# A change to a kernel

A Trainium2 kernel in raw Bass. Each change is traced through the code before it is run; then its result is given, and at the end why.

## The inputs

From the reference program:

~~~python
D_MODEL = 1024
BATCH = 1
SEQ = 512
DEPTH = 2
DEC_BATCH = 8
DEC_SEQ = 1
PAST_LEN = 1024
PAGE_SIZE = 128
DN_HEADS = 4
DN_DK = 128
DN_DV = 128
DN_CONV = 4
DN_CHUNK = 64
DA_HEADS = 4
DA_DH = 64
DA_DV = 2 * DA_DH
FFN_DIM = ((8 * D_MODEL // 3 + 127) // 128) * 128
PLE_DIM = 256
Q_BLOCK = 128
RMS_EPS = 1e-6
DN_QK = DN_HEADS * DN_DK
DN_V = DN_HEADS * DN_DV
DN_CONV_CH = 2 * DN_QK + DN_V
DA_QK = DA_HEADS * 2 * DA_DH
DA_V = DA_HEADS * DA_DV
IN_WIDTHS = (DN_CONV_CH, DN_V, DN_HEADS, DN_HEADS, DA_QK, DA_QK, DA_V, D_MODEL, D_MODEL)
D_IN = DN_CONV_CH + DN_V + 2 * DN_HEADS + 2 * DA_QK + DA_V + 2 * D_MODEL
kernel_name = "hybrid_deltanet_diffattn_macaron_step"
~~~

The reference program's inputs, by name, type and shape:

~~~text
x_prompt: float32 [1, 512, 1024]
x_sample: float32 [8, 1, 1024]
cache_k: float32 [2, 80, 128, 4, 128]
cache_v: float32 [2, 80, 128, 4, 128]
state_delta: float32 [2, 8, 4, 128, 128]
state_conv: float32 [2, 8, 3, 1536]
page_table: int32 [8, 8]
p_prompt: float32 [2, 1, 512, 256]
p_sample: float32 [2, 8, 1, 256]
norm_ffn1: float32 [2, 1024]
ffn1_w1: float32 [2, 1024, 2816]
ffn1_w3: float32 [2, 1024, 2816]
ffn1_w2: float32 [2, 2816, 1024]
norm_mix: float32 [2, 1024]
w_in: float32 [2, 1024, 5640]
dn_conv_w: float32 [2, 4, 1536]
dn_a_log: float32 [2, 4]
dn_dt_bias: float32 [2, 4]
dn_norm: float32 [2, 128]
da_lambda_q1: float32 [2, 64]
da_lambda_k1: float32 [2, 64]
da_lambda_q2: float32 [2, 64]
da_lambda_k2: float32 [2, 64]
da_norm: float32 [2, 128]
w_a: float32 [2, 512, 1024]
w_b: float32 [2, 512, 1024]
w_o: float32 [2, 1024, 1024]
norm_ffn2: float32 [2, 1024]
ffn2_w1: float32 [2, 1024, 2816]
ffn2_w3: float32 [2, 1024, 2816]
ffn2_w2: float32 [2, 2816, 1024]
norm_ple: float32 [2, 1024]
w_ple_gate: float32 [2, 1024, 1024]
w_ple: float32 [2, 256, 1024]
norm_final: float32 [1024]
~~~

## The kernel

This version passes the check below. Parts that the changes do not touch are left out, as marked.

~~~python
import math
from contextlib import ExitStack
import numpy as np
import concourse.bass as bass
from concourse import mybir
ALU = mybir.AluOpType
ACT = mybir.ActivationFunctionType
AXX = mybir.AxisListType.X
F32 = mybir.dt.float32
R32 = mybir.dt.float32r
I32 = mybir.dt.int32
P = 128
# ... lines 13 to 15 left out
NSEQ = 8
T = SEQ + NSEQ
HT = T // 2
DEPTH = 2
H = 4
# ... lines 21 to 52 left out
M_SEL = M_MAP + 2
M_HM = M_SEL + NSEQ * H
M_SM = M_HM + H
NCM = M_SM + 4
# ... lines 57 to 69 left out
def mixer_constants():
# ... lines 71 to 81 left out
    for l in range(LV):
        c[:, M_ML + CH * l:M_ML + CH * (l + 1)] = (x >> (l + 1) == r >> (l + 1)) & (x >> l & 1 == 1) & (r >> l & 1 == 0)
    c[:, M_I64:M_I64 + CH] = r == x
    d = np.arange(SEQ)[None, :] - (SEQ - P)
    c[:, M_DIST:M_DIST + SEQ] = np.where(d <= i, d - i, NEG)
    for h in range(H):
        slope = 2.0 ** (-8.0 * (h + 1) / H) / SCALE
        for m in range(2):
            for q in range(NSEQ):
                row = 32 * h + NSEQ * m + q
                c[row, M_BIAS:M_BIAS + PAST] = -slope * (PAST - np.arange(PAST))
                c[row, M_CMAT + q * H + h] = 1.0
                c[row, M_OWN + q] = 1.0
                c[row, M_MAP + m] = 1.0
    for g in range(4):
        for q in range(NSEQ):
            for h in range(H):
# ... lines 99 to 106 stand in the diff
        self.sem, self.steps, self.iters, self.bias, self.count = sem, steps, iters, bias, 0
    def at(self, step, layer, i=0):
        n = len(self.steps)
        return layer * (self.iters * n) + i * n + (self.bias + self.steps.index(step) + 1)
    def on(self, step, layer):
        self.count = self.count + 1
        assert self.at(step, layer) == self.bias + self.count, (step, layer, self.count)
        return self.sem
    def begin(self, layer, i=0):
        n = len(self.steps)
        return layer * (self.iters * n) + i * n + self.bias
def hybrid_trunk(nc, A, O):
    ctx = ExitStack()
    with ctx:
        base = [(nc.sbuf_base + 31) // 32 * 32]
        def at(name, shape, dt, offset):
            return nc.alloc_sbuf_tensor_at(name, shape, dt, offset=offset)
# ... lines 124 to 128 left out
            def sb(self, name, shape, dt=F32):
                t = at(name, shape, dt, self.at)
                self.at += size(shape)
                return t
        top = Region(base[0])
        sb = top.sb
        X = sb("X", [P, KD, T])
        h_at = top.at
        Hh = sb("Hh", [P, KD, T], R32)
        Hl = sb("Hl", [P, KD, T], R32)
# ... lines 139 to 142 left out
        whi = sb("whi", [P, 2, 2048], R32)
        wlo_at = top.at
        wlo = sb("wlo", [P, 2, 2048], R32)
# ... lines 146 to 155 left out
        PTl = at("PTl", [P, 2, T], R32, top.at - size([P, 2, T]))
# ... lines 157 to 160 left out
        PTh = at("PTh", [P, 2, T], R32, top.at - size([P, 2, T]))
        g_at = top.at
        Gh = sb("Gh", [P, KF, T], R32)
        Gl = sb("Gl", [P, KF, T], R32)
        assert top.at <= nc.sbuf_usable_end, (top.at, nc.sbuf_usable_end)
        end = nc.sbuf_usable_end
        mix = Region(g_at)
        U = mix.sb("U", [P, NU, T])
        cm_at = mix.at
        CM = mix.sb("CM", [P, NCM])
# ... lines 171 to 184 left out
        dv, qk, bk = (mix.sb(n, [P, NSEQ, H]) for n in ("dv", "qk", "bk"))
        ucol, ocol = mix.sb("ucol", [P, 4, H]), mix.sb("ocol", [P, 4, H])
# ... lines 187 to 189 left out
        Cm, Co = mix.sb("Cm", [P, NSEQ * H]), mix.sb("Co", [P, NSEQ * H])
        po, aq = mix.sb("po", [P, NSEQ, H]), mix.sb("aq", [P, H, NSEQ])
        mx, nm, sm, rc = (mix.sb(n, [P, 2, 2]) for n in ("mx", "nm", "sm", "rc"))
        rawtail = mix.sb("rawtail", [P, NCONV, 11])
        scr_at = mix.at
        s0 = Region(scr_at)
        wba = s0.sb("wba", [P, KD, 32])
        wbg = s0.sb("wbg", [P, KD, 32])
        BA = s0.sb("BA", [P, T])
        assert s0.at <= scr_at + 16384, s0.at - scr_at
        s1 = Region(scr_at + 16384)
        scin = s1.sb("scin", [P, NCONV, 24])
        csam = s1.sb("csam", [P, NCONV, NSEQ])
        ctmp = s1.sb("ctmp", [P, NCONV, NSEQ])
        G2 = [P, 2, SEQ]
        d = Region(scr_at)
# ... lines 206 to 211 stand in the diff
        x0 = Region(raw_at)
        st1 = x0.sb("st1", [P, 4, SEQ])
        Tm, W = x0.sb("Tm", G2), x0.sb("W", G2)
        sc = at("sc", [P, 2, 2, SEQ], F32, raw_at + 8192)
        hr = Region(h_at)
        Ke, Kd, Vt = (hr.sb(n, [P, 4, SEQ]) for n in ("Ke", "Kd", "Vt"))
        st0 = at("st0", [P, 4, SEQ], F32, hr.at)
        S, Sd, vn = hr.sb("S", [P, 2, H, P]), hr.sb("Sd", [P, H, P]), hr.sb("vn", [P, 2, 2 * P])
        srow = hr.sb("srow", [P, P])
        assert hr.at <= raw_at
        aT = at("aT", [P, 4, SEQ], F32, pt_at)
        assert tmp_at + size([P, 2, T]) >= pt_at + 8192
        st = (st0, st1)
        Lx, Lb = (at(n, [P, SEQ], F32, tmp_at + 2048 * m) for m, n in enumerate(("Lx", "Lb")))
        Zx, Eb = (at(n, [P, SEQ], F32, tb_at + 2048 * m) for m, n in enumerate(("Zx", "Eb")))
        Es = at("Es", [P, PAST], F32, tmp_at)
        Osb = at("Osb", [P, SEQ], F32, scr_at + 13312)
        bias = [at(f"bias{n}", [P, SEQ], F32, o) for n, o in enumerate((h_at + 2 * T * 4, scr_at + 13312))]
# ... lines 230 to 237 stand in the diff
        Mh = at("Mh", [P, KD, T], R32, g_at + 8 * T * 4)
        sg = at("sg", [P, 2, KD, T], F32, cm_at)
        Ml = at("Ml", [P, KD, T], R32, cm_at)
        assert cm_at + 2 * KD * T * 4 <= end
        z = Region(g_at)
        lrow = z.sb("lrow", [P, 8 * HD])
        lpr = z.sb("lpr", [P, 4 * HD])
        lsum = z.sb("lsum", [P, 4])
        pg = at("pg", [P, 2, 2, T], F32, g_at)
        pu = at("pu", [P, KD, T], F32, g_at + 4 * T * 4)
        yr = Region(g_at)
        yT = yr.sb("yT", [P, KD, T])
        ps = ctx.enter_context(nc.psum_tensor("ps", [P, 8, 512], F32))
        ident = CC[:, C_ID:C_ID + P]
        ones = CC[:, C_ONE:C_ONE + P]
        eps = CC[:, C_EPS:C_EPS + 1]
# ... lines 254 to 286 left out
        def track(name, steps, iters=1, bias=0):
            return Track(sem(name), steps.split(), iters, bias)
# ... lines 289 to 305 left out
        t_pe = track("t_pe", "ba tok gcum sab")
        t_dve = track("t_dve", "csam ba bt ax g kdx sexp sab")
        t_act = track("t_act", "csam w beta softplus decays asam")
        l_act = track("l_act", "sq0 sq1 rt0 rt1", 4)
        l_pe = track("l_pe", "sum0 sum1", 4)
        l_dve = track("l_dve", "n0 n1", 4)
        def per(steps, *of):
            return " ".join(f"{n}{g}" for g in of for n in steps.split())
        lv = " ".join(f"w{l}0 w{l}1 t{l}0 u{l}0 t{l}1 u{l}1" for l in levels[:-1])
        d_pe = track("d_pe", "e0 qk0 x00 x01 kt0 vt0 kt1 vt1 e1 qk1 x10 kt2 vt2 x11 kt3 vt3 u00 t00 u01 t01 "
                     + lv + " w50 w51 u50 u51 kc0 kc1 vn0 ds0 " + " ".join(f"vn{n} c{n - 1}" + (f" o{n // 2 - 1}" if n % 2 == 0 else "") + f" ds{n}" for n in range(1, 8)) + " c7 o3")
        d_dve = track("d_dve", "z0 lb0 at0 nt0 qd00 z1 qd01 ke0 kd0 ke1 kd1 lb1 at1 nt1 qd10 qd11 ke2 kd2 ke3 kd3 t00 t01 "
                      + " ".join(f"t{l}0 t{l}1" for l in levels[:-1]) + " kc0 kc1 " + " ".join(f"vn{n} s{n} sd{n}" for n in range(7)) + " vn7 s7")
        d_act = track("d_act", "l0 x00 x01 vt0 vt1 l1 x10 x11 vt2 vt3 u00 u01 "
                      + " ".join(f"w{l}0 w{l}1 u{l}0 u{l}1" for l in levels) + " " + " ".join(f"c{2 * p} c{2 * p + 1} o{p}" for p in range(4)))
        d_pool = track("d_pool", " ".join(f"m{l}0 m{l}1" for l in range(LV)))
        s_pe = track("s_pe", " ".join(f"q{b} r{b} t{b} o{b}0 o{b}1 o{b}2 o{b}3" for b in range(2)))
        s_dve = track("s_dve", "cols " + " ".join(f"z{b} q{b} u{b} x{b} m{b} o{b}0 o{b}1 o{b}2 o{b}3" for b in range(2)))
        s_pool = track("s_pool", "a0 a1")
        q_pe = track("q_pe", "k0 k1 own " + " ".join(f"k{j}" for j in range(2, 16)) + " p " + " ".join(f"v{j}" for j in range(16)) + " so")
        q_dve = track("q_dve", "qz own k0 max c pz o")
        q_act = track("q_act", "exp os")
        q_pool = track("q_pool", "qz pz")
        NI = 4 * H
        def item(i):
# ... lines 331 to 338 stand in the diff
        n_act = track("n_act", " ".join(f"rt{k - 1} sq{k} yh{k - 1}" if k else "sq0" for k in range(8)) + " rt7 yh7")
        n_pe = track("n_pe", " ".join(f"sum{k}" for k in range(8)))
        n_dve = track("n_dve", " ".join(f"y{k} yl{k}" for k in range(8)))
        g_act = track("g_act", " ".join(f"s{n}" for n in range(8)) + " h0 h1 h2 h3")
        g_dve = track("g_dve", "m0 l0 m1 l1 m2 l2 m3 l3")
        p_act = track("p_act", "hi")
        p_dve = track("p_dve", "lo")
        e_act = track("e_act", "s", 4)
        e_dve = track("e_dve", "x", 4)
        block = ctx.enter_context(nc.Block())
        def page_index(sp_, n):
            return sp_.value_load(pages[0:1, n:n + 1], min_val=0, max_val=A["cache_v"].shape[1] - 1)
        def cache_pages(sp_, cache, L, t, known):
            s, half = (t % NSEQ, t // NSEQ) if t < 16 else ((t - 16) // 2, t % 2)
            for g in range(4):
                n = s * NPAGE + half * 4 + g
                pg = known[n] if n in known else page_index(sp_, n)
# ... lines 356 to 360 left out
        def _(sp_):
# ... lines 362 to 381 left out
            def state_store(L, b):
                sp_.wait_ge(s_dve.sem, s_dve.at(f"o{b}3", L))
# ... lines 384 to 396 left out
            for L in range(DEPTH):
# ... lines 398 to 400 left out
                sp_.dma_start(CM[:, :], A["const_mix"]).then_inc(cm_load, 16)
# ... lines 402 to 439 left out
                sp_.wait_ge(d_dve.sem, d_dve.at("s7", L))
# ... lines 441 to 443 left out
                sp_.wait_ge(a_pe.sem, a_pe.at("at33", L))
                load(L, B_GATE + 1, 1, A["w_gate"][L, 1])
                sp_.wait_ge(a_pe.sem, a_pe.at("out3", L))
# ... lines 447 to 470 left out
        def eq(x):
            return x.unsqueeze(2).broadcast_to([x.shape[0], x.shape[1], P])
        def heads(x):
            return x.unsqueeze(1).broadcast_to([P, H, P])
# ... lines 475 to 484 left out
        def col4(x):
            return x.unsqueeze(2).broadcast_to([x.shape[0], x.shape[1], P])
        def grid(x):
            return x.rearrange("p (x a c) -> p a x c", x=4, a=2)
        def rows(o):
            return CM[:, o:o + CH].unsqueeze(1).broadcast_to([P, 2 * H, CH])
        def flat(x):
            return x.rearrange("p (a c) -> p a c", c=CH)
        def inner(x):
            return x.rearrange("p t h -> p (t h)").unsqueeze(2).broadcast_to([P, 2 * H, CH])
# ... lines 495 to 497 left out
        def _(pe):
# ... lines 499 to 585 left out
            def tr(out, in_, rows=P):
                return nc.tensor.transpose(out, in_, CC[0:rows, C_ID:C_ID + rows])
# ... lines 588 to 590 left out
            for L in range(DEPTH):
# ... lines 592 to 621 left out
                nc.tensor.matmul(ps[0:NSEQ, 6, 64:72], BA[:, SEQ:T], CC[:, C_FOLD:C_FOLD + 2 * H], start=True, stop=True
                                 ).then_inc(t_pe.on("tok", L), 1)
# ... lines 624 to 631 left out
                nc.tensor.matmul(ps[:, 7, 0:16], CM[:, M_UP:M_UP + P], gv, start=True, stop=True)
                nc.tensor.matmul(ps[:, 7, 16:32], CM[:, M_BD:M_BD + P], gv, start=True, stop=True)
                for b in range(2):
                    last = nc.tensor.matmul(ps[:, 7, 32 + 16 * b:48 + 16 * b], CM[:, M_HALF + P * b:M_HALF + P * (b + 1)], gv,
# ... lines 636 to 644 left out
                def decay(G):
                    pe.wait_ge(d_dve.sem, d_dve.at(f"z{G}", L))
# ... lines 647 to 650 left out
                    nc.tensor.matmul(ps[:, 4, :], CM[:, M_GT:M_GT + P], Zx[:, :], start=True, stop=True).then_inc(d_pe.on(f"e{G}", L), 1)
                def grams(G):
                    if G:
                        pe.wait_ge(d_dve.sem, d_dve.at("nt0", L))
# ... lines 655 to 663 left out
                def expand(G, b):
# ... lines 665 to 669 left out
                    nc.tensor.matmul(ps[:, 7, :], CM[:, M_HALF + P * b:M_HALF + P * (b + 1)], Zx[:, :], start=True, stop=True
                                     ).then_inc(d_pe.on(f"x{G}{b}", L), 1)
                def tokens(p):
# ... lines 673 to 675 left out
                    else:
                        pe.wait_ge(d_dve.sem, d_dve.at(f"kd{p - 2}", L))
                        pe.wait_ge(d_act.sem, d_act.at(f"vt{p - 2}", L))
                    for v in range(2):
# ... lines 680 to 683 left out
                        last.then_inc(d_pe.on(f"vt{p}" if v else f"kt{p}", L), 1)
# ... lines 685 to 691 left out
                def invert_first(G):
                    pe.wait_ge(d_pool.sem, d_pool.at(f"m0{G}", L))
                    if G:
                        pe.wait_ge(d_dve.sem, d_dve.at("kd3", L))
                        pe.wait_ge(d_act.sem, d_act.at("vt2", L))
                    else:
                        pe.wait_ge(d_act.sem, d_act.at("x11", L))
                        pe.wait_ge(d_dve.sem, d_dve.at("nt1", L))
# ... lines 700 to 702 left out
                    cells(TB[G], n0, lambda r, c: CM[r, M_I64:M_I64 + CH], None, False).then_inc(d_pe.on(f"t0{G}", L), 1)
                def invert_low(l, G):
                    pe.wait_ge(d_pool.sem, d_pool.at(f"m{l}{G}", L))
                    pe.wait_ge(d_dve.sem, d_dve.at(f"t{l - 1}{G}", L))
# ... lines 707 to 723 left out
                def state_read(b):
                    pe.wait_ge(st_load[b], L * 16 + 16)
                    pe.wait_ge(s_dve.sem, s_dve.at(f"z{b}", L))
                    if b:
                        pe.wait_ge(s_dve.sem, s_dve.at("o03", L))
                    else:
                        pe.wait_ge(d_act.sem, d_act.at("vt3", L))
                    for s in range(4):
                        for h in range(H):
                            o = P * s + 32 * h
                            last = nc.tensor.matmul(ps[32 * h:32 * h + 32, 3, 384:512], dqz[:, o:o + 32], st[b][:, s, h * P:(h + 1) * P],
                                                    start=s == 0, stop=s == 3)
                    last.then_inc(s_pe.on(f"q{b}", L), 1)
                def state_back(b):
                    pe.wait_ge(s_dve.sem, s_dve.at(f"q{b}", L))
                    last = tr(ps[:, 3, 384:512], srow[:, :])
                    if b == 0:
                        last = nc.tensor.matmul(ps[:, 3, 32:64], ones, qk[:, :, :].rearrange("p s h -> p (s h)"), start=True, stop=True)
# ... lines 742 to 749 stand in the diff
                                     ).then_inc(s_pe.on(f"o{b}{s}", L), 1)
                def own_score():
                    pe.wait_ge(q_dve.sem, q_dve.at("qz", L))
                    pe.wait_ge(d_act.sem, d_act.at("vt3", L))
                    for h in range(H):
                        last = nc.tensor.matmul(ps[32 * h:32 * h + 32, 3, 320:320 + NSEQ], qa[:, h, :], U[:, U_K + h, SEQ:T], start=True, stop=True)
                    last.then_inc(q_pe.on("own", L), 1)
                def key(t):
                    s, half = t % NSEQ, t // NSEQ
                    cache_ready(pe, L, t)
                    if s == 0 and half:
                        pe.wait_ge(q_dve.sem, q_dve.at("k0", L))
                    elif s == 0:
                        pe.wait_ge(q_dve.sem, q_dve.at("qz", L))
                        pe.wait_ge(d_dve.sem, d_dve.at("nt1", L))
                    for h in range(H):
# ... lines 766 to 769 left out
                def probs():
                    pe.wait_ge(q_dve.sem, q_dve.at("c", L))
                    pe.wait_ge(d_dve.sem, d_dve.at("kc0", L))
# ... lines 773 to 775 left out
                def value(j):
                    s, half = j // 2, j % 2
                    cache_ready(pe, L, 16 + j)
                    if j == 0:
                        pe.wait_ge(q_dve.sem, q_dve.at("pz", L))
                        pe.wait_ge(s_dve.sem, s_dve.at("o13", L))
# ... lines 782 to 785 left out
                def sample_out():
                    pe.wait_ge(q_act.sem, q_act.at("os", L))
                    for h in range(H):
                        last = nc.tensor.matmul(ps[:, 3, h * NSEQ:(h + 1) * NSEQ], Osb[:, h * P:(h + 1) * P],
                                                CM[:, M_SEL + h * NSEQ:M_SEL + (h + 1) * NSEQ], start=True, stop=True)
                    last.then_inc(q_pe.on("so", L), 1)
                def att_tok(h):
# ... lines 793 to 796 left out
                    for t in range(4):
                        last = tr(ps[:, 6, t * P:(t + 1) * P], U[:, U_V + h, t * P:(t + 1) * P])
                    last.then_inc(a_pe.on(f"vt{h}", L), 1)
                def att_scores(h, q):
                    n = (q + 1) * P
                    if h or q:
                        pe.wait_ge(a_dve.sem, a_dve.at(f"max{h}{q - 1}" if q else f"max{h - 1}3", L))
                    else:
                        pe.wait_ge(d_dve.sem, d_dve.at("kc0", L))
                    for m in range(2):
                        r = slice(HD * m, HD * (m + 1))
                        last = nc.tensor.matmul(ps[:, 4 + m, 0:n], U[r, U_Q + h, q * P:(q + 1) * P], U[r, U_K + h, 0:n],
                                                start=True, stop=True)
                    last.then_inc(a_pe.on(f"score{h}{q}", L), 1)
                def att_tr(h, q):
                    pe.wait_ge(a_dve.sem, a_dve.at(f"attn{h}{q}", L))
                    pe.wait_ge(a_act.sem, a_act.at(f"at{h}{q - 1}" if q else f"vt{h}", L))
                    for t in range(q + 1):
                        last = tr(ps[:, 6, t * P:(t + 1) * P], sc[:, q % 2, 0, t * P:(t + 1) * P])
                    last.then_inc(a_pe.on(f"at{h}{q}", L), 1)
                def att_out(h):
# ... lines 818 to 822 left out
                    last.then_inc(a_pe.on(f"out{h}", L), 1)
                def scan_new(n):
                    G, x = n // 4, n % 4
                    if n:
                        pe.wait_ge(d_dve.sem, d_dve.at(f"s{n - 1}", L))
                    else:
                        pe.wait_ge(d_dve.sem, d_dve.at("kc1", L))
                        pe.wait_ge(d_act.sem, d_act.at("u51", L))
                    for a in range(2):
                        for h in (2 * a, 2 * a + 1):
                            b = part(h % 2)
                            last = nc.tensor.matmul(ps[b, 0, wide(0, h)], Ui[b, G, cell(x, h)], Vt[b, n // 2, wide(n % 2, h)],
                                                    start=True, stop=n == 0)
                        if n:
                            for h in (2 * a, 2 * a + 1):
                                last = nc.tensor.matmul(ps[part(h % 2), 0, wide(0, h)], U[:, 4 + h, CH * n:CH * (n + 1)],
                                                        S[:, n % 2, turn(h), :], start=False, stop=True)
                    last.then_inc(d_pe.on(f"vn{n}", L), 1)
                def scan_state(n):
                    pe.wait_ge(d_dve.sem, d_dve.at(f"vn{n}", L))
                    if n:
                        pe.wait_ge(d_act.sem, d_act.at(f"c{n - 1}", L))
                    for h in range(H):
                        b = part(h % 2)
                        last = nc.tensor.matmul(ps[:, 1 + h % 2, wide(0, h)], Kd[b, n // 2, wide(n % 2, h)], vn[b, n % 2, wide(0, h)],
                                                start=True, stop=True)
# ... lines 849 to 854 stand in the diff
                        if n:
                            for h in (2 * a, 2 * a + 1):
                                nc.tensor.matmul(out(h), U[:, h, CH * n:CH * (n + 1)], S[:, n % 2, turn(h), :], start=True, stop=False)
                        for h in (2 * a, 2 * a + 1):
                            b = part(h % 2)
                            last = nc.tensor.matmul(out(h), attnT[b, G, cell(x, h)], vn[b, n % 2, wide(0, h)], start=n == 0, stop=True)
                    last.then_inc(d_pe.on(f"c{n}", L), 1)
                def scan_turn(p):
                    pe.wait_ge(d_act.sem, d_act.at(f"c{2 * p + 1}", L))
                    if p:
                        pe.wait_ge(a_act.sem, a_act.at(f"out{p - 1}", L))
                    else:
                        pe.wait_ge(q_dve.sem, q_dve.at("pz", L))
                    for t in range(4):
                        last = tr(ps[:, 7, t * P:(t + 1) * P], Vt[:, 0, t * P:(t + 1) * P])
                    last.then_inc(d_pe.on(f"o{p}", L), 1)
                decay(0)
# ... lines 872 to 912 left out
                    if l == 1:
                        state_outer(0, 1)
                    elif l == 2:
                        state_outer(0, 3)
                    elif l == 3:
                        state_back(1)
                    elif l == 4:
                        state_outer(1, 0)
                    else:
                        state_outer(1, 2)
                    if l < LV - 1:
                        key(3 * l + 3)
                    invert(l, 1)
                kcd(0)
                kcd(1)
                att_tok(0)
# ... lines 929 to 934 stand in the diff
                        att_tr(*divmod(i - 2, 4))
                    if i > 1 and i % 4 == 1:
                        scan_turn(i // 4 - 1)
                    if i < NI:
                        if i % 2:
                            scan_state(i // 2)
                        else:
                            scan_new(i // 2)
                    if i > 1 and i % 2 == 0 and i <= NI:
                        scan_out(i // 2 - 1)
# ... lines 945 to 951 stand in the diff
                sample_out()
                pe.wait_ge(d_dve.sem, d_dve.at("s7", L))
                pe.wait_ge(d_act.sem, d_act.at("o3", L))
                def head_sum(k):
                    pe.wait_ge(n_act.sem, n_act.at(f"sq{k}", L))
                    if k > 1:
                        pe.wait_ge(n_act.sem, n_act.at(f"rt{k - 2}", L))
                    else:
                        pe.wait_ge(a_act.sem, a_act.at("out3", L))
                    for c in range(2):
                        last = nc.tensor.matmul(ps[:, 4 + 2 * (k % 2) + c, 0:HT], ones, tb[:, k % 2, c * HT:(c + 1) * HT],
                                                start=True, stop=True)
                    last.then_inc(n_pe.on(f"sum{k}", L), 1)
                def gate_mid(j):
                    head_sum(j)
                    if j == 0:
# ... lines 968 to 1026 left out
        def split_chunk_dve(dve, L, nj, m, par):
# ... lines 1028 to 1031 left out
            nc.vector.scalar_tensor_tensor(out=col(Hl, m), in0=Xc(m), scalar=gain(L, nj, m), in1=col(Hh, m).bitcast(F32),
                                           op0=ALU.mult, op1=ALU.subtract).then_inc(h_ready, 1)
# ... lines 1034 to 1042 left out
        def _(act):
# ... lines 1044 to 1099 left out
            for L in range(DEPTH):
# ... lines 1101 to 1156 left out
                def decay(G):
                    act.wait_ge(d_pe.sem, d_pe.at(f"e{G}", L))
                    if G:
                        act.wait_ge(d_dve.sem, d_dve.at("nt0", L))
# ... lines 1161 to 1163 left out
                def expand(G, b):
                    act.wait_ge(d_pe.sem, d_pe.at(f"x{G}{b}", L))
                    if G or b:
                        act.wait_ge(d_dve.sem, d_dve.at("qd00" if b and not G else f"qd{G}0" if b else "qd01", L))
                    A_(Eb[:, :], ps[:, 7, :], ACT.Exp).then_inc(d_act.on(f"x{G}{b}", L), 1)
                def values(p):
                    act.wait_ge(d_pe.sem, d_pe.at(f"vt{p}", L))
                    A_(Vt[:, p, :], ps[:, 1 + 2 * (p % 2), :], ACT.Copy).then_inc(d_act.on(f"vt{p}", L), 1)
# ... lines 1172 to 1180 left out
                def att_tok(h):
                    act.wait_ge(a_pe.sem, a_pe.at(f"vt{h}", L))
                    if h > 1:
                        act.wait_ge(a_pe.sem, a_pe.at(f"out{h - 2}", L))
                    A_(vtok[:, h % 2, :], ps[:, 6, :], ACT.Copy).then_inc(a_act.on(f"vt{h}", L), 1)
# ... lines 1186 to 1192 left out
                def att_tr(h, q):
                    act.wait_ge(a_pe.sem, a_pe.at(f"at{h}{q}", L))
                    A_(aT[:, 0:q + 1, q * P:(q + 1) * P], ps[:, 6, 0:(q + 1) * P].rearrange("p (t c) -> p t c", c=P), ACT.Copy
                       ).then_inc(a_act.on(f"at{h}{q}", L), 1)
                def att_out(h):
                    act.wait_ge(a_pe.sem, a_pe.at(f"out{h}", L))
# ... lines 1199 to 1232 left out
                for i in range(NI + 2):
                    if i >= 6 and i % 4 == 2:
                        att_out((i - 6) // 4)
                    if i > 1:
                        att_tr(*divmod(i - 2, 4))
# ... lines 1238 to 1241 left out
                    if i < NI:
                        if i > 1 and i % 4 == 1:
                            att_tok(i // 4)
                        att_exp(*divmod(i, 4))
                        if i in (9, 11, 13):
                            normal((i - 9) // 2)
                    elif i == NI:
# ... lines 1249 to 1259 left out
                act.wait_ge(s_dve.sem, s_dve.at("o13", L))
# ... lines 1261 to 1347 left out
        def _(pool):
            for s_, v in ((split_done, FREE), (block_done, FREE), (evac, FREE), (h_ready, FREE), (gl_done, FREE), (cv_done, 2)):
                pool.sem_inc(s_, v)
            def lo(L, n, p, cols=2048):
                pool.wait_ge(hi_done, L * NB + n + 1)
                nc.gpsimd.tensor_tensor(wlo[:, p, 0:cols], raw[:, p, 0:cols], whi[:, p, 0:cols].bitcast(F32), ALU.subtract
# ... lines 1354 to 1358 left out
            def ffn(L, nb, hid):
                with pool.Fori(0, KF // 2) as i:
                    for p in range(2):
                        pool.wait_ge(gh_done, L * 2 * KF + 2 * i + (hid * KF + p + 1))
                        nc.gpsimd.tensor_tensor(col(Gl, 2 * i + p), tb[:, p, :], col(Gh, 2 * i + p).bitcast(F32), ALU.subtract
                                                ).then_inc(gl_done, 1)
            for L in range(DEPTH):
# ... lines 1366 to 1370 left out
                def mask(l, G):
# ... lines 1372 to 1374 left out
                    else:
                        pool.wait_ge(d_dve.sem, d_dve.at(f"nt{G}", L))
# ... lines 1377 to 1381 left out
                def decay(b):
                    pool.wait_ge(s_dve.sem, s_dve.at(f"x{b}", L))
                    x = st[b][:, :, :].rearrange("p s (h c) -> p (s h) c", h=H)
                    nc.gpsimd.tensor_tensor(x, x, col4(sab[:, 0, 4 * b:4 * b + 4, :].rearrange("p s h -> p (s h)"))
                                            .broadcast_to([P, 4 * H, P]), ALU.mult).then_inc(s_pool.on(f"a{b}", L), 1)
# ... lines 1387 to 1398 left out
                for h in range(H):
                    if h > 1:
                        pool.wait_ge(a_dve.sem, a_dve.at(f"max{h - 2}3", L))
                    elif h == 0:
                        pool.wait_ge(d_dve.sem, d_dve.at("kc1", L))
                    nc.gpsimd.tensor_scalar(bias[h % 2][:, :], CM[:, M_DIST:M_DIST + SEQ], CC[:, C_SLOPE + h:C_SLOPE + h + 1], None, ALU.mult
# ... lines 1405 to 1407 left out
        def _(dve):
            V = nc.vector
            def TT(out, a_, b_, op):
                return V.tensor_tensor(out, a_, b_, op)
            def done(L, n):
                dve.wait_ge(block_done, L * NB + n + (FREE + 1))
            def lo(L, n, p, cols=2048):
                dve.wait_ge(hi_done, L * NB + n + 1)
                TT(wlo[:, p, 0:cols], raw[:, p, 0:cols], whi[:, p, 0:cols].bitcast(F32), ALU.subtract).then_inc(split_done, 1)
# ... lines 1417 to 1421 left out
            def ffn(L, nb, ub, nj, hid):
# ... lines 1423 to 1449 left out
                if hid:
                    dve.wait_ge(p_act.sem, p_act.at("hi", L))
                    TT(PTl[:, :, :], PT[:, :, :], PTh[:, :, :].bitcast(F32), ALU.subtract).then_inc(p_dve.sem, 1)
# ... lines 1453 to 1462 left out
            TT(wlo[:, 0, 0:1024], raw[:, 0, 0:1024], whi[:, 0, 0:1024].bitcast(F32), ALU.subtract).then_inc(first_lo, 1)
            dve.wait_ge(par_load, 16)
            dve.wait_ge(hh_ready, 1)
            V.scalar_tensor_tensor(out=Hl[:, 0, :], in0=X[:, 0, :], scalar=gain(0, 0, 0), in1=Hh[:, 0, :].bitcast(F32),
                                   op0=ALU.mult, op1=ALU.subtract).then_inc(h_ready, 1)
            dve.wait_ge(hi_done, 1)
            TT(wlo[:, 0, 1024:2048], raw[:, 0, 1024:2048], whi[:, 0, 1024:2048].bitcast(F32), ALU.subtract).then_inc(split_done, 1)
# ... lines 1470 to 1482 left out
            TT(bcast[:, 0:2], lsum[:, 0:2], lsum[:, 2:4], ALU.subtract)
            dve.drain()
            TT(bcast[:, 0:2], bcast[:, 0:2], CC[:, C_LI:C_LI + 2], ALU.add)
            for L in range(DEPTH):
# ... lines 1487 to 1521 left out
                def taps(j):
                    o = L * (CONV * NCONV) + j * NCONV
                    return convw[:, o:o + NCONV].unsqueeze(2).broadcast_to([P, NCONV, NSEQ])
# ... lines 1525 to 1548 left out
                dve.wait_ge(t_pe.sem, t_pe.at("tok", L))
# ... lines 1550 to 1572 left out
                TT(kdx[:, :, :], ps[:, 7, 16:32].rearrange("p (c h) -> p c h", h=H), gcs[:, :, :], ALU.subtract
# ... lines 1574 to 1577 left out
                id8 = CC[0:NSEQ, C_ID:C_ID + NSEQ].unsqueeze(2).broadcast_to([NSEQ, NSEQ, H])
                for n, x in enumerate((sp, beta)):
                    last = TT(sexp[:, n, :, :], x[0:NSEQ, 4, :].unsqueeze(1).broadcast_to([NSEQ, NSEQ, H]), id8, ALU.mult)
# ... lines 1581 to 1587 left out
                def spread(G):
# ... lines 1589 to 1591 left out
                    TT(z, inner(g), rows(M_UPC), ALU.mult).then_inc(d_dve.on(f"z{G}", L), 1)
                def decays(G):
# ... lines 1594 to 1596 left out
                    TT(flat(Lb[:, :]), flat(Lx[:, :]), inner(negb[:, 2 * G:2 * G + 2, :]), ALU.mult).then_inc(d_dve.on(f"lb{G}", L), 1)
                    dve.wait_ge(d_pe.sem, d_pe.at(f"qk{G}", L))
                    gram = ps[:, 5:7, :].rearrange("p y (z a c) -> p (y z) a c", a=2, c=CH)
                    TT(flat(attnT[:, G, :]), flat(Lx[:, :]), gram[:, :, 0], ALU.mult).then_inc(d_dve.on(f"at{G}", L), 1)
                    dve.drain()
                    TT(flat(NT[:, G, :]), flat(Lb[:, :]), gram[:, :, 1], ALU.mult).then_inc(d_dve.on(f"nt{G}", L), 1)
                def queries(G, b):
                    dve.wait_ge(d_act.sem, d_act.at(f"x{G}{b}", L))
                    q = U[:, b:4:2, 256 * G:256 * (G + 1)].rearrange("p a (x c) -> p a x c", x=4)
                    TT(q, q, grid(Eb[:, :]), ALU.mult).then_inc(d_dve.on(f"qd{G}{b}", L), 1)
                def keys(p):
                    dve.wait_ge(d_pe.sem, d_pe.at(f"kt{p}", L))
                    k = bank4(2 * (p % 2))
                    TT(Ke[:, p, :].rearrange("p (h c) -> p h c", h=H), k, col4(egn[:, p, :]), ALU.mult).then_inc(d_dve.on(f"ke{p}", L), 1)
                    TT(Kd[:, p, :].rearrange("p (h c) -> p h c", h=H), k, col4(ekd[:, p, :]), ALU.mult).then_inc(d_dve.on(f"kd{p}", L), 1)
                def level(l, G):
                    dve.wait_ge(d_pe.sem, d_pe.at(f"t{l}{G}", L))
                    V.tensor_copy(Tm[:, G, :], ps[:, TB[G], :]).then_inc(d_dve.on(f"t{l}{G}", L), 1)
                def kcd(G):
# ... lines 1616 to 1619 left out
                    last.then_inc(d_dve.on(f"kc{G}", L), 1)
                def state_spread(b):
                    if b == 0:
                        dve.wait_ge(d_pe.sem, d_pe.at("vt3", L))
                        V.memset(dqz[:, :], 0.0)
                        dve.drain()
                    for s in range(4):
                        x = dqz[:, P * s:P * (s + 1)].rearrange("p (h c) -> p h c", c=32)
                        last = V.tensor_copy(x[:, :, 2 * s:2 * s + 2], dq[:, 4 * b + s, :, :])
                    last.then_inc(s_dve.on(f"z{b}", L), 1)
                def state_copy(b):
                    dve.wait_ge(s_pe.sem, s_pe.at(f"q{b}", L))
                    V.tensor_copy(srow[:, :], ps[:, 3, 384:512]).then_inc(s_dve.on(f"q{b}", L), 1)
                def state_new(b):
                    dve.wait_ge(s_pe.sem, s_pe.at(f"r{b}", L))
                    skq = ps[:, 3, 384:512].rearrange("p (h c) -> p h c", c=32)[:, :, 0:8].rearrange("p h (s a) -> p s h a", a=2)
                    a_ = sab[:, 0, 4 * b:4 * b + 4, :]
                    TT(ucol[:, :, :], skq[:, :, :, 0], a_, ALU.mult)
                    TT(ocol[:, :, :], skq[:, :, :, 1], a_, ALU.mult)
# ... lines 1639 to 1654 stand in the diff
                        dve.wait_ge(s_pool.sem, s_pool.at(f"a{b}", L))
                    dve.wait_ge(s_pe.sem, s_pe.at(f"o{b}{s}", L))
                    TT(st[b][:, s, :], st[b][:, s, :], ps[:, 3, :], ALU.add).then_inc(s_dve.on(f"o{b}{s}", L), 1)
                def query_mask():
                    dve.wait_ge(q_pool.sem, q_pool.at("qz", L))
                    v = qz[:, :].rearrange("p (s c) -> p s c", c=129)
                    for m in range(2):
                        r = slice(HD * m, HD * (m + 1))
                        V.tensor_copy(v[r, :, NSEQ * m:NSEQ * m + 97:32], U[r, U_Q:U_Q + H, SEQ:T].rearrange("p h s -> p s h"))
                        last = V.tensor_copy(qa[r, :, NSEQ * m:NSEQ * (m + 1)], U[r, U_Q:U_Q + H, SEQ:T])
                    last.then_inc(q_dve.on("qz", L), 1)
                def own_sum():
                    dve.wait_ge(s_pe.sem, s_pe.at("r0", L))
                    TT(ownx[:, :], CM[:, M_OWN:M_OWN + NSEQ], ps[:, 3, 320:320 + NSEQ], ALU.mult)
                    dve.drain()
                    V.reduce_sum(own[:, :], ownx[:, :], AXX).then_inc(q_dve.on("own", L), 1)
                def scores(half):
                    dve.wait_ge(q_pe.sem, q_pe.at(f"k{8 * half + 7}", L))
                    last = TT(Es[:, half * SEQ:(half + 1) * SEQ], CM[:, M_BIAS + half * SEQ:M_BIAS + (half + 1) * SEQ], ps[:, 6, :], ALU.add)
# ... lines 1674 to 1682 left out
                def coefs():
                    dve.wait_ge(q_act.sem, q_act.at("exp", L))
                    TT(ls[:, :], ls[:, :], eo[:, :], ALU.add)
                    V.scalar_tensor_tensor(out=cf[:, :], in0=CM[:, M_MAP + 1:M_MAP + 2], scalar=nlam[:, 0:1],
                                           in1=CM[:, M_MAP:M_MAP + 1], op0=ALU.mult, op1=ALU.add)
# ... lines 1688 to 1692 left out
                    V.tensor_scalar(Cm[:, :], CM[:, M_CMAT:M_CMAT + NSEQ * H], cf[:, 0:1], None, ALU.mult)
# ... lines 1694 to 1701 left out
                def att_max(h, q):
                    n = (q + 1) * P
                    dve.wait_ge(a_pe.sem, a_pe.at(f"score{h}{q}", L))
                    if q > 1:
                        dve.wait_ge(a_pe.sem, a_pe.at(f"at{h}{q - 2}", L))
                    elif h:
                        dve.wait_ge(a_pe.sem, a_pe.at(f"at{h - 1}{q + 2}", L))
                    if q == 0:
                        dve.wait_ge(a_pool.sem, a_pool.at(f"b{h}", L))
                    for m in range(2):
                        V.tensor_tensor_reduce(out=sc[:, q % 2, m, 0:n], in0=bias[h % 2][:, SEQ - n:SEQ], in1=ps[:, 4 + m, 0:n],
                                               scale=1.0, scalar=NEG, op0=ALU.add, op1=ALU.max, accum_out=mx[:, q % 2, m:m + 1])
                    dve.drain()
                    V.tensor_scalar(nm[:, q % 2, :], mx[:, q % 2, :], -SCALE, None, ALU.mult).then_inc(a_dve.on(f"max{h}{q}", L), 1)
                def att_probs(h, q):
                    n, j = (q + 1) * P, q % 2
                    dve.wait_ge(a_act.sem, a_act.at(f"exp{h}{q}", L))
                    V.reciprocal(rc[:, j, :], sm[:, j, :])
                    dve.drain()
                    TT(rc[:, j, 1:2], rc[:, j, 1:2], nlam[:, :], ALU.mult)
                    V.tensor_scalar(sc[:, j, 0, 0:n], sc[:, j, 0, 0:n], rc[:, j, 0:1], None, ALU.mult)
                    dve.drain()
                    V.scalar_tensor_tensor(out=sc[:, j, 0, 0:n], in0=sc[:, j, 1, 0:n], scalar=rc[:, j, 1:2], in1=sc[:, j, 0, 0:n],
                                           op0=ALU.mult, op1=ALU.add).then_inc(a_dve.on(f"attn{h}{q}", L), 1)
                def scan_new(n):
                    dve.wait_ge(d_pe.sem, d_pe.at(f"vn{n}", L))
                    b = beta[:, n // 2, 2 * (n % 2):2 * (n % 2) + 2]
                    TT(vn[:, n % 2, :].rearrange("p (a c) -> p a c", a=2), ps[:, 0, 0:256].rearrange("p (a c) -> p a c", a=2), col4(b), ALU.mult
                       ).then_inc(d_dve.on(f"vn{n}", L), 1)
                def scan_state(n):
# ... lines 1732 to 1739 left out
                    last.then_inc(d_dve.on(f"s{n}", L), 1)
                    if n < 7:
                        dve.drain()
                        TT(sd, new, dl[:, :, n + 1, :].unsqueeze(3).broadcast_to([P, 2, 2, P]), ALU.mult).then_inc(d_dve.on(f"sd{n}", L), 1)
# ... lines 1744 to 1748 left out
                V.tensor_copy(dv[:, :, :], U[:, 8:12, SEQ:T].rearrange("p h s -> p s h"))
                dve.drain()
                TT(bk[:, :, :], dq[:, :, :, 0], sab[:, 1, :, :], ALU.mult)
                TT(qk[:, :, :], dq[:, :, :, 0], dq[:, :, :, 1], ALU.mult).then_inc(s_dve.on("cols", L), 1)
# ... lines 1753 to 1788 left out
                    elif l == 3:
                        state_new(1)
                    elif l == 4:
                        state_add(1, 0)
                    if l < LV - 1:
                        level(l, 1)
                    if l == 3:
                        state_rows(1)
                scores(1)
                state_add(1, 1)
                state_add(1, 2)
                coefs()
                kcd(0)
                kcd(1)
                state_add(1, 3)
                prob_mask()
                dve.wait_ge(st_out[0], L * 16 + 16)
# ... lines 1806 to 1819 stand in the diff
                for m in range(KD):
                    dve.wait_ge(hg_done, L * KD + m + 1)
                    if m == 0:
                        dve.wait_ge(d_pe.sem, d_pe.at("o3", L))
                    V.scalar_tensor_tensor(out=Hl[:, m, :], in0=X[:, m, :], scalar=gain(L, 1, m), in1=Hh[:, m, :].bitcast(F32),
                                           op0=ALU.mult, op1=ALU.subtract).then_inc(hl_done, 1)
                dve.wait_ge(q_pe.sem, q_pe.at("v15", L))
                lo(L, B_GATE + 1, 1)
                dve.wait_ge(q_pe.sem, q_pe.at("so", L))
                TT(aq[:, :, :], U[:, U_V:U_V + 4, SEQ:T], po[:, :, :].rearrange("p s h -> p h s"), ALU.mult)
                dve.drain()
                TT(U[:, U_Q:U_Q + 4, SEQ:T], aq[:, :, :], ps[:, 3, 0:32].rearrange("p (h s) -> p h s", h=H), ALU.add
                   ).then_inc(q_dve.on("o", L), 1)
                dve.wait_ge(kv_out, L * 16 + 16)
                dve.wait_ge(tail_out, L * 32 + 32)
                dve.wait_ge(s_out, L * 32 + 32)
                dve.wait_ge(st_out[1], L * 16 + 16)
# ... lines 1837 to 1854 left out
                def head_low(k):
                    y = U[:, 8 + k if k < 4 else U_Q + k - 4, :]
                    dve.wait_ge(n_act.sem, n_act.at(f"yh{k}", L))
                    TT(Yl[:, k, :], y, Yh[:, k, :].bitcast(F32), ALU.subtract).then_inc(n_dve.on(f"yl{k}", L), 1)
# ... lines 1859 to 1866 left out
                for t, (i, j) in enumerate(AB):
# ... lines 1868 to 1876 left out
                    if j:
# ... lines 1878 to 1882 left out
                        TT(Ml[:, 2 * i:2 * i + 2, :], x, Mh[:, 2 * i:2 * i + 2, :].bitcast(F32), ALU.subtract
# ... lines 1884 to 1906 left out
                def low(m):
                    dve.wait_ge(hh_ready, L * NH + KD * 4 + m + 1)
                    V.scalar_tensor_tensor(out=Hl[:, m, :], in0=X[:, m, :], scalar=gain(L, 4, m), in1=Hh[:, m, :].bitcast(F32),
                                           op0=ALU.mult, op1=ALU.subtract).then_inc(h_ready, 1)
# ... lines 1911 to 1986 left out
def layout(a):
# ... lines 1988 to 1994 left out
    both = np.stack([a["dn_a_log"], a["dn_dt_bias"]])
    halves = np.repeat(both.reshape(2, DEPTH, 1, H // 2, 2).repeat(8, 2).reshape(2 * DEPTH, 16, 2).transpose(2, 0, 1), CH, 0)
    whole = np.broadcast_to(both.reshape(1, 2 * DEPTH, H), (P, 2 * DEPTH, H))
    gate = np.concatenate([halves, whole], 2).reshape(P, 4 * NV)
    lam = np.broadcast_to(np.concatenate(lam), (P, 8 * HD))
# ... lines 2000 to 2044 left out
~~~

## The check

Each version is built for the chip and then run in the instruction-level simulator with its race detector on. The run must end, and the outputs must be finite and agree with the reference within bounds. A version can fail by a data race, a semaphore race, a deadlock, NaN or inf, wrong values, a read of memory that it has not written, or a refusal by the build. The simulator fills memory that was never written with NaN and refuses most reads of bytes that still belong to an earlier tile. The race detector takes semaphore waits and drains, with what follows from them, as order. Queue order serves between TensorE's matmuls and transposes, except in the row-tile case below; on another engine it does not order a compute instruction's write after an earlier compute instruction's read, whatever the distance. It also counts as data races, when nothing orders them, two engines on one PSUM bank and 32-partition quadrant, reads included; two matmuls from different row tiles of one tiling mode into one bank and quadrant; and two Pool instructions in which different Q7 cores both read or both write the same 16 partitions, the cores being counted from each operand's start partition. A wait on an engine's compute instruction covers its earlier compute instructions. Most reads of SBUF or PSUM bytes last written under another tensor's name are refused, padding included.

## Change 1, to the kernel above

~~~diff
--- before.py
+++ after.py
@@ -99,8 +99,8 @@
                 c[32 * g + q * H + h, M_SEL + h * NSEQ + q] = 1.0
     for q in range(4):
         for h in range(H):
-            c[q * H + h, M_HM + h] = 1.0
-            c[q * H + h, M_SM + q] = 1.0
+            c[q * H + h:3 * 4 * H:4 * H, M_HM + h] = 1.0
+            c[q * H + h:3 * 4 * H:4 * H, M_SM + q] = 1.0
     return c
 class Track:
     def __init__(self, sem, steps, iters, bias):
@@ -206,6 +206,8 @@
         Ui, NT = d.sb("Ui", G2), d.sb("NT", G2)
         NTl = d.sb("NTl", [P, 2, 2, SEQ])
         attnT = d.sb("attnT", G2)
+        bk3 = d.sb("bk3", [P, 3, 4, H])
+        u3 = d.sb("u3", [P, 3, 4, H])
         assert d.at <= end, (d.at, end)
         Sfin = at("Sfin", [P, H, P], F32, scr_at)
         Pz = at("Pz", [P, NPAGE, 288], F32, scr_at + 4096)
@@ -230,8 +232,9 @@
         qz = at("qz", [P, NSEQ * 129], F32, pt_at)
         vtok = at("vtok", [P, 2, SEQ], F32, tb_at)
         dqz = at("dqz", [P, SEQ], F32, g_at + 8 * T * 4)
-        bkm = at("bkm", [16, 4, P], F32, g_at + (8 + 3) * T * 4)
-        Uz = at("Uz", [16, H, P], F32, g_at + (8 + 2) * T * 4)
+        R3 = 3 * 4 * H
+        bkm = at("bkm", [R3, 4, P], R32, g_at + (8 + 3) * T * 4)
+        Uz = at("Uz", [R3, H, P], R32, g_at + (8 + 2) * T * 4)
         kb = [at(f"kb{n}", [P, 4, SEQ], F32, o) for n, o in enumerate((whi_at, wlo_at, whi_at + 8192, wlo_at + 8192))]
         Yh = at("Yh", [P, KD, T], R32, g_at)
         Yl = at("Yl", [P, KD, T], R32, g_at + U_K * T * 4)
@@ -331,8 +334,8 @@
             return f"{i // 4}{i % 4}"
         def stage(i, turned, tok, now, out):
             return ((f" {out}{(i - 6) // 4}" if i >= 6 and i % 4 == 2 else "") + (f" {turned}{item(i - 2)}" if i > 1 else "")
-                    + (f" {tok}{i // 4}" if i < NI and i % 4 == 1 and i > 1 else "") + (f" {now}{item(i)}" if i < NI else ""))
-        a_pe = track("a_pe", "vt0" + "".join(stage(i, "at", "vt", "score", "out") for i in range(NI + 2)) + " out3")
+                    + (f" {tok}{i // 4}" if i < NI and i % 4 == 1 and i > 1 else "") + (f" {now}{item(i)}" if now and i < NI else ""))
+        a_pe = track("a_pe", "vt0" + "".join((f" score{item(i)}" if i < NI else "") + stage(i, "at", "vt", "", "out") for i in range(NI + 2)) + " out3")
         a_dve = track("a_dve", " ".join((f"max{item(i)}" if i < NI else "") + (f" attn{item(i - 1)}" if i else "") for i in range(NI + 1)))
         a_act = track("a_act", "vt0" + "".join(stage(i, "at", "vt", "exp", "out") for i in range(NI + 2)) + " out3")
         a_pool = track("a_pool", " ".join(f"b{h}" for h in range(H)))
@@ -742,8 +745,8 @@
                     last.then_inc(s_pe.on(f"r{b}", L), 1)
                 def state_turn(b):
                     pe.wait_ge(s_dve.sem, s_dve.at(f"u{b}", L))
-                    tr(ps[0:16, 3, 64:192], bk[:, 4 * b:4 * b + 4, :].rearrange("p s h -> p (s h)"))
-                    tr(ps[0:16, 3, 192:320], ucol[:, :, :].rearrange("p s h -> p (s h)")).then_inc(s_pe.on(f"t{b}", L), 1)
+                    tr(ps[0:R3, 3, 64:192], bk3[:, :, :, :].rearrange("p r s h -> p (r s h)"))
+                    tr(ps[0:R3, 3, 192:320], u3[:, :, :, :].rearrange("p r s h -> p (r s h)")).then_inc(s_pe.on(f"t{b}", L), 1)
                 def state_outer(b, s):
                     pe.wait_ge(s_dve.sem, s_dve.at(f"o{b}{s - 1}" if s else f"m{b}", L))
                     nc.tensor.matmul(ps[:, 3, :], bkm[:, s, :], Uz[:, :, :].rearrange("p h c -> p (h c)"), start=True, stop=True
@@ -849,6 +852,8 @@
                     last.then_inc(d_pe.on(f"ds{n}", L), 1)
                 def scan_out(n):
                     G, x, y = n // 4, n % 4, n % 2
+                    if n == 7:
+                        pe.wait_ge(d_dve.sem, d_dve.at("s7", L))
                     def out(h):
                         return ps[part(h % 2), 1 + y, 256 + h // 2 * P:256 + (h // 2 + 1) * P]
                     for a in range(2):
@@ -929,6 +934,8 @@
                 state_outer(1, 3)
                 probs()
                 for i in range(NI + 2):
+                    if i < NI:
+                        att_scores(*divmod(i, 4))
                     if i >= 6 and i % 4 == 2:
                         att_out((i - 6) // 4)
                     if i > 1:
@@ -945,7 +952,6 @@
                     if i < NI:
                         if i > 1 and i % 4 == 1:
                             att_tok(i // 4)
-                        att_scores(*divmod(i, 4))
                     for j in range(sum(VALUES[0:i]), sum(VALUES[0:i + 1])):
                         value(j)
                 att_out(H - 1)
@@ -1639,16 +1645,24 @@
                     if b == 0:
                         TT(qk[:, :, :], ps[:, 3, 32:64].rearrange("p (s h) -> p s h", h=H), sab[:, 1, :, :], ALU.mult)
                     dve.drain()
-                    TT(ucol[:, :, :], dv[:, 4 * b:4 * b + 4, :], ucol[:, :, :], ALU.subtract).then_inc(s_dve.on(f"u{b}", L), 1)
-                    dve.drain()
+                    TT(ucol[:, :, :], dv[:, 4 * b:4 * b + 4, :], ucol[:, :, :], ALU.subtract)
+                    bkb = bk[:, 4 * b:4 * b + 4, :]
+                    V.tensor_copy(bk3[:, 0, :, :].bitcast(R32), bkb)
+                    V.tensor_copy(bk3[:, 1, :, :].bitcast(R32), bkb)
+                    dve.drain()
+                    V.tensor_copy(u3[:, 0, :, :].bitcast(R32), ucol[:, :, :])
+                    V.tensor_copy(u3[:, 2, :, :].bitcast(R32), ucol[:, :, :])
+                    TT(bk3[:, 2, :, :], bkb, bk3[:, 0, :, :], ALU.subtract)
+                    dve.drain()
+                    TT(u3[:, 1, :, :], ucol[:, :, :], u3[:, 0, :, :], ALU.subtract).then_inc(s_dve.on(f"u{b}", L), 1)
                     TT(aq[:, :, 0:4].rearrange("p h s -> p s h"), ucol[:, :, :], qk[:, 4 * b:4 * b + 4, :], ALU.mult)
                     dve.drain()
                     TT(U[:, 8:12, SEQ + 4 * b:SEQ + 4 * b + 4], ocol[:, :, :].rearrange("p s h -> p h s"), aq[:, :, 0:4], ALU.add
                        ).then_inc(s_dve.on(f"x{b}", L), 1)
                 def state_rows(b):
                     dve.wait_ge(s_pe.sem, s_pe.at(f"t{b}", L))
-                    TT(bkm[:, :, :], ps[0:16, 3, 64:192].unsqueeze(1).broadcast_to([16, 4, P]), col4(CM[0:16, M_SM:M_SM + 4]), ALU.mult)
-                    TT(Uz[:, :, :], ps[0:16, 3, 192:320].unsqueeze(1).broadcast_to([16, H, P]), col4(CM[0:16, M_HM:M_HM + H]), ALU.mult
+                    TT(bkm[:, :, :], ps[0:R3, 3, 64:192].unsqueeze(1).broadcast_to([R3, 4, P]), col4(CM[0:R3, M_SM:M_SM + 4]), ALU.mult)
+                    TT(Uz[:, :, :], ps[0:R3, 3, 192:320].unsqueeze(1).broadcast_to([R3, H, P]), col4(CM[0:R3, M_HM:M_HM + H]), ALU.mult
                        ).then_inc(s_dve.on(f"m{b}", L), 1)
                 def state_add(b, s):
                     if s == 0:
@@ -1806,14 +1820,14 @@
                 dve.wait_ge(d_pe.sem, d_pe.at("u51", L))
                 for i in range(NI + 1):
                     if i < NI:
+                        att_max(*divmod(i, 4))
+                    if i:
+                        att_probs(*divmod(i - 1, 4))
+                    if i < NI:
                         if i % 2:
                             scan_state(i // 2)
                         else:
                             scan_new(i // 2)
-                    if i < NI:
-                        att_max(*divmod(i, 4))
-                    if i:
-                        att_probs(*divmod(i - 1, 4))
                 dve.wait_ge(q_pe.sem, q_pe.at("v13", L))
                 dve.wait_ge(split_done, L * NB + (B_GATE + FREE))
                 lo(L, B_GATE, 0)
~~~

### Trace

1. The hunks in order.
- `mixer_constants`: `M_HM` and `M_SM` get ones on rows `q*H+h`, +16, +32.
- Region `d`: new F32 tensors `bk3`, `u3`, `[P,3,4,H]`.
- `bkm`, `Uz`: 16 rows become `R3` = 48, dtype F32 becomes R32, offsets unchanged.
- `a_pe` track: `score` moves to the front of each stage.
- PE `state_turn`: transposes `bk3`, `u3` into `ps[0:48, 3, ...]`.
- PE `scan_out`: waits on `s7` when `n == 7`.
- PE loop: `att_scores` moves from the end of trip `i` to its start (two hunks).
- DVE `state_new`: writes `bk3`, `u3`; the `u{b}` increment moves; drains rearranged.
- DVE `state_rows`: 48 rows.
- DVE loop: `att_max`, `att_probs` now precede the scan steps.

2. Do masks and arithmetic agree? For q=0,h=0 the slice `0:48:16` gives rows 0, 16, 32; for q=3,h=3 it gives 15, 31, 47. `"p (r s h)"` puts index `16r+4s+h` on the same rows. `bk3` holds hi, hi, lo and `u3` holds hi, lo, hi, so the 48-row contraction sums hi·hi + hi·lo + lo·hi. Only lo·lo is dropped. The layout is consistent.

3. Space and writers. `bk3` and `u3` take 48×4 = 192 B each per partition. The growth is small and the total cannot be formed. Bytes per partition of `bkm` and `Uz` stay 2048, inside one 2080 B row of `U` (T = 520). All three slices of each new tensor are written under its own name before `u{b}`. `Sfin` and `Pz` lie within the first 13312 B of `scr_at`, and `bk3` starts at 4096+4096+8192+4096 = 20480, clear of those and of `Osb`. `scin`, `csam`, `ctmp` start at 16384; `NCONV` is left out, so their end cannot be placed.

4. DVE order inside `state_new`. The `ucol` subtract is followed by a drain, then the `u3` copies read `ucol`. The `bk3[:,0]` copy precedes that same drain, and `bk3[:,2]` reads it after. `u3[:,0]` is drained before `u3[:,1]` reads it. `aq` reads `ucol` two drains after its write. The rewrite of `bk3` in `state_new(1)` follows the wait on `r1`, which comes after `t0` in the `s_pe` track, so the PE reads of batch 0 are complete. `u{b}` sits on the last write and covers the earlier ones.

5. PSUM bank 3 on 48 partitions. The transposes now write quadrants 0 and 1. They wait on `u{b}`, which now fires after more DVE work and still after the `skq` and `qk` reads. `own_sum` reads the whole bank 3, quadrant 0 included, so whatever ordered it against the 16-row transposes is bank-wide in effect; its call site is left out. `state_outer` waits on `m{b}` before writing the bank. Quadrant 1 adds no new partner.

6. Is the float32r matmul legal? `matmul(ps[:, 3, :], bkm[:, s, :], Uz...)` has K=48, M=128, N=512, both operands R32, start partition 0, one bank. DVE writes into R32 tensors already occur (`Hl`, `wlo`), here with one PSUM input each. On K=48 with float32r the Trainium skill does not say.

7. Track order on PE. The new string per stage is score, out, at, vt. The code gives `att_scores`, `att_out`, `att_tr`, then `att_tok`, so the assert in `on` holds. `a_dve` keeps max, attn; `d_dve` keeps vn, s, sd. Waits use names, so their values follow.

8. Is there a cycle? PE trip i: score(i) needs max(i-1). DVE trip i: max(i) needs score(i) and at(i-2); attn(i-1) needs exp(i-1); then the scan step.
- i=0: score00 needs `kc0`; max00 needs `b0`, which needs `kc1`; PE `scan_new(0)` needs `kc1`, `u51`; DVE `vn0` follows.
- i=1: score01 needs max00; PE `scan_state(0)` needs DVE `vn0` of trip 0; attn00 needs exp00.
- i=2: score02 needs max01; at00 needs attn00 from DVE trip 1; `scan_new(1)` needs `s0` from DVE trip 1; max02 needs at00 from PE trip 2.
- i=5: `scan_turn(0)` needs `c1` from trip 4; `att_tok(1)` waits are left out. ACT trip 5 copies vt1 before exp11, and DVE needs exp11 only in trip 6.
- i=16, 17: at32 needs attn32 (DVE 15), at33 needs attn33 (DVE 16).
In this chain each PE wait in trip i points at DVE trip i-1 or earlier, and each DVE wait at PE trip i or earlier. No cycle appears in the printed lines; the ACT scan copies and `normal` are left out.

9. Banks 4 and 5. score(i) still waits on max(i-1), the only reader. For score00 the wait on `kc0` is unchanged, and the move only passes `scan_new(0)`. `probs()` precedes it either way, on the same engine; its banks are left out.

10. Banks 1 and 2 in `scan_out`. It writes columns 256 onward of bank `1+y`, the banks holding `ds` that DVE `scan_state` reads. `scan_out(i//2-1)` runs in even trips directly after `scan_new(i//2)`, which waits on `s{n-1}`. At i=2: `scan_new(1)` waits `s0`, then `scan_out(0)`. At i=14: `s6`, then `scan_out(6)`. At i=16 no `scan_new` runs, and `scan_out(7)` writes bank 2. In the old order `s7` preceded attn32 on DVE, so at32 implied it. In the new order `s7` follows attn32, which breaks that chain. The added `pe.wait_ge(d_dve.sem, d_dve.at("s7", L))` restores it, and `s7` needs only `ds7` from PE trip 15.

11. Did other implied orders go? PE `scan_new(n)` writes bank 0 after `s{n-1}`, which covers DVE `vn{n-1}`. PE `scan_state(n)` waits on `vn{n}`, which covers `s{n-1}` and `sd{n-1}`, and on `c{n-1}`. DVE writes `vn[:, n%2]` after PE `vn{n}`, later in the `d_pe` track than `c{n-2}` and `ds{n-2}`. DVE `scan_state(n)` writes the `S` slot read by `scan_out(n-1)`; `c{n-1}` precedes `ds{n}` in the track.

12. Neighbours on DVE. `att_max` now opens the loop after waits on `st_out[0]` and `u51`, which guard `sc` against `Tm` and `W`; both stay ahead of it. Same-engine write after read on `sc`: max(i) waits on at(i-2), which followed attn(i-2). On `rc`: attn(i-1) rewrites the slot read by attn(i-3), ordered by the drain in `att_max(i)`; at i=16 exp33 follows max33, which follows attn31 and a drain. `Sd`: `scan_state(n+1)` reads it with the drains of `att_max` between, and rewrites it after its own drain. After the loop `s7` precedes attn33, as before.

13. Weighing. No fault follows from the printed lines. The riskiest access is the `scan_out(7)` write to bank 2 against the DVE read of `ds7`, closed by the new wait on `s7`. Remaining doubt lies in the 48-row float32r matmul, the margin under `end`, and the omitted ACT waits. The forecast is a pass.

Verdict before the run: it passes the check (chance of passing: 66 in 100).

### Result

The version passed the check. It also gave the right result on a Trainium2 chip.

## Why change 1 passed

A near version failed with a data race:

~~~text
PsumBankConflict: PSUM bank conflict (core 0): PE WRITE(ps) and the earlier DVE READ(ps) both use PSUM bank 2, partitions 0-31, and nothing orders them: the earlier instruction is DVE instruction #560 and engine PE is only synchronized with DVE instructions through #559.
Prior Instruction I-18760 : DVE TensorTensor wait:S[d_pe]>=76 out=[dt.float32@Sfin_119_set:[[512, 128], [1, 512]]] in=[dt.float32@Sd_130_set:[[512, 128], [1, 512]], dt.float32@ps_set+512:[[4096, 128], [512, 2], [1, 256]]] op=AluOpType.add  update:S[d_dve]++1
[cut]
~~~

From that version to this one:

~~~diff
--- before.py
+++ after.py
@@ -853,4 +853,6 @@
                 def scan_out(n):
                     G, x, y = n // 4, n % 4, n % 2
+                    if n == 7:
+                        pe.wait_ge(d_dve.sem, d_dve.at("s7", L))
                     def out(h):
                         return ps[part(h % 2), 1 + y, 256 + h // 2 * P:256 + (h // 2 + 1) * P]
~~~

The most fragile place is `scan_out(7)`. With `y = n % 2` = 1 it writes `ps[part(h % 2), 1 + y, 256 + ...]`, bank 2, while DVE `scan_state(7)` reads the `ds7` result from banks 1 and 2. The message states the rule: two engines on one bank and quadrant need an order. The Trainium skill, "PSUM — Partial Sum Buffer", says the same and adds that disjoint columns still collide on the chip.

For n up to 6, PE `scan_new(n + 1)` waits on `s{n}` in the same trip. At i = 16, `i < NI` is false, so that wait is absent. In the kernel before the change, DVE ran `scan_state(7)` ahead of `attn32`, and the wait in `att_tr` on `attn32` covered `s7`. The change puts `att_probs` first, so `s7` follows `attn32`. The line `pe.wait_ge(d_dve.sem, d_dve.at("s7", L))` restores the order, and it is the only difference from the near version.

The message fits: I-18760 adds `Sd` and a PSUM operand into `Sfin`, waits `d_pe` >= 76, which is the position of `ds7` in the track for layer 0, and increments `d_dve`. PE was synchronized through #559, one instruction short of #560. The PE write is not named in the printed part, but `scan_out(7)` writes bank 2, and the wait placed ahead of it is all that the passing version adds.

The trace in hindsight. Step 10 decided it: the missing `scan_new` at i = 16, the broken chain through `attn32`, and the new wait on `s7`. The near version's conflict on bank 2 matches.

Step 12 is false on one point: it has `st_out[0]` guard `sc` against `Tm` and `W`. `sc` lies on the bytes of `Tm` and `W`, for which `u51` is the wait; `st0` shares its bytes with `S`, `Sd` and `vn`, so a wait on the store of `st0` concerns those. Step 5 is wrong that `own_sum` reads the whole of bank 3: it reads columns 320 to 327, on all 128 partitions. Neither slip changes the step's conclusion, since both waits stay ahead of the loop and conflicts go by bank and quadrant.

Steps resting on left-out lines: 3 (`NCONV`, the total under `end`), 5 (call site of `own_sum`), 8 (ACT waits, `att_tok`), 9 (banks of `probs`), 10 to 12 (part of the body of DVE `scan_state`, so the waits behind `s7`, the `S` slot and the read of `Sd` were assumed). Step 6 left the 48-row float32r matmul open.

The pass settles space, the absence of a cycle and of reported races. The chip run shows that matmul gives right values for these inputs.

To carry over. When a change reorders steps on one engine's queue, list the waits that covered a PSUM reader only through the old order, and run the last trip by hand, where a guard such as `i < NI` drops the step that carried the wait. Check by bank and quadrant, not by columns.
